# HGRN2 chunked recurrence: intra-chunk score matmuls, output accumulation and the carried state regrouped around PE row tiles

A Trainium2 kernel in Tile, reviewed for correctness before it was run.

## The reference

~~~python
import jax
import jax.numpy as jnp
from jax import lax
import numpy as np
D_MODEL = 1024
BATCH = 1
SEQ = 1024
DEPTH = 2
D_MIX = D_MODEL
GROUP_WIDTH = D_MIX // 4
MLA_V_DIM = 64
MLA_HEADS = GROUP_WIDTH // MLA_V_DIM
MLA_NOPE_DIM = 64
MLA_ROPE_DIM = 32
MLA_QK_DIM = MLA_NOPE_DIM + MLA_ROPE_DIM
MLA_Q_LORA = 3 * D_MODEL // 16
MLA_KV_LORA = D_MODEL // 8
ROPE_THETA = 10000.0
ATTN_BLOCK = 128
POOL_WINDOWS = (2, 4, 8, 16)
POOL_GROUP = GROUP_WIDTH // len(POOL_WINDOWS)
HGRN_DK = 64
HGRN_DV = 64
HGRN_HEADS = GROUP_WIDTH // HGRN_DV
HGRN_CHUNK = 128
CONV_CH = GROUP_WIDTH
CONV_K = 31
N_EXPERT_GROUPS = 4
EXPERTS_PER_GROUP = 8
N_EXPERTS = N_EXPERT_GROUPS * EXPERTS_PER_GROUP
TOP_K = 2
D_EXPERT = D_MODEL // 2
MOE_BLOCK = 128
EPS = 1e-6
IN_SIZES = (MLA_Q_LORA, MLA_KV_LORA, MLA_ROPE_DIM, GROUP_WIDTH,
            HGRN_HEADS * HGRN_DK, HGRN_HEADS * HGRN_DK, HGRN_HEADS * HGRN_DV, HGRN_HEADS * HGRN_DV,
            2 * CONV_CH)
IN_COLS = sum(IN_SIZES)
IN_OFFSETS = tuple(int(v) for v in np.cumsum(IN_SIZES)[:-1])
kernel_name = 'hybrid_parallel_heads_hmoe'
def rms_norm(x, g):
    xf = x.astype(jnp.float32)
    y = xf * lax.rsqrt(jnp.mean(xf * xf, axis=-1, keepdims=True) + EPS)
    return (y * g.astype(jnp.float32)).astype(x.dtype)
def layer_norm(x, g, b):
    xf = x.astype(jnp.float32)
    mu = jnp.mean(xf, axis=-1, keepdims=True)
    var = jnp.mean(jnp.square(xf - mu), axis=-1, keepdims=True)
    y = (xf - mu) * lax.rsqrt(var + EPS)
    return (y * g.astype(jnp.float32) + b.astype(jnp.float32)).astype(x.dtype)
def rope_tables(positions):
    half = MLA_ROPE_DIM // 2
    inv_freq = ROPE_THETA ** (-jnp.arange(half, dtype=jnp.float32) / half)
    ang = positions.astype(jnp.float32)[..., None] * inv_freq
    return jnp.cos(ang)[:, :, None, :], jnp.sin(ang)[:, :, None, :]
def apply_rope(x, cos, sin):
    x1, x2 = jnp.split(x, 2, axis=-1)
    cos = cos.astype(x.dtype)
    sin = sin.astype(x.dtype)
    return jnp.concatenate([x1 * cos - x2 * sin, x1 * sin + x2 * cos], axis=-1)
def causal_attention(q, k, v):
    B, S, H, Dq = q.shape
    nb = S // ATTN_BLOCK
    qb = q.reshape(B, nb, ATTN_BLOCK, H, Dq).transpose(1, 0, 2, 3, 4)
    starts = jnp.arange(nb, dtype=jnp.int32) * ATTN_BLOCK
    kpos = jnp.arange(S, dtype=jnp.int32)
    scale = MLA_QK_DIM ** -0.5
    def block(args):
        qi, st = args
        s = jnp.einsum('bqhd,bkhd->bhqk', qi, k).astype(jnp.float32) * scale
        qpos = st + jnp.arange(ATTN_BLOCK, dtype=jnp.int32)
        s = jnp.where(kpos[None, :] <= qpos[:, None], s, -1e30)
        p = jax.nn.softmax(s, axis=-1).astype(v.dtype)
        return jnp.einsum('bhqk,bkhd->bqhd', p, v)
    o = lax.map(block, (qb, starts))
    return o.transpose(1, 0, 2, 3, 4).reshape(B, S, H, v.shape[-1])
def mla_mixer(cq, ckv, krope, cos, sin, q_a_g, w_uq, kv_a_g, w_ukv, q_g, k_g):
    B, S, _ = cq.shape
    q = (rms_norm(cq, q_a_g) @ w_uq).reshape(B, S, MLA_HEADS, MLA_QK_DIM)
    kv = (rms_norm(ckv, kv_a_g) @ w_ukv).reshape(B, S, MLA_HEADS, MLA_NOPE_DIM + MLA_V_DIM)
    k_nope, v = jnp.split(kv, [MLA_NOPE_DIM], axis=-1)
    k_rope = jnp.broadcast_to(krope[:, :, None, :], (B, S, MLA_HEADS, MLA_ROPE_DIM))
    k = jnp.concatenate([k_nope, k_rope], axis=-1)
    q = rms_norm(q, q_g)
    k = rms_norm(k, k_g)
    q = jnp.concatenate([q[..., :MLA_NOPE_DIM], apply_rope(q[..., MLA_NOPE_DIM:], cos, sin)], axis=-1)
    k = jnp.concatenate([k[..., :MLA_NOPE_DIM], apply_rope(k[..., MLA_NOPE_DIM:], cos, sin)], axis=-1)
    o = causal_attention(q, k, v)
    return o.reshape(B, S, MLA_HEADS * MLA_V_DIM)
def pool_mixer(u, w_pool, scale):
    B, S, _ = u.shape
    uf = u.astype(jnp.float32).reshape(B, S, len(POOL_WINDOWS), POOL_GROUP)
    cs = jnp.cumsum(uf, axis=1)
    t1 = jnp.arange(1, S + 1, dtype=jnp.float32)
    outs = []
    for gi, w in enumerate(POOL_WINDOWS):
        csg = cs[:, :, gi]
        lag = jnp.pad(csg, ((0, 0), (w, 0), (0, 0)))[:, :S]
        mean = (csg - lag) / jnp.minimum(t1, w)[None, :, None]
        outs.append(mean - uf[:, :, gi])
    pooled = jnp.stack(outs, axis=2).astype(u.dtype)
    y = jnp.einsum('bsgc,gcd->bsgd', pooled, w_pool)
    return y.reshape(B, S, GROUP_WIDTH) * scale
def gated_recurrence_chunked(q, k, v, logf):
    B, S, H, DK = q.shape
    DV = v.shape[-1]
    nc = S // HGRN_CHUNK
    def to_chunks(a):
        return a.reshape(B, nc, HGRN_CHUNK, H, a.shape[-1]).transpose(1, 0, 3, 2, 4)
    causal = jnp.tril(jnp.ones((HGRN_CHUNK, HGRN_CHUNK), dtype=bool))
    def step(state, inp):
        qc, kc, vc, lc = inp
        b = jnp.cumsum(lc, axis=2)
        o_inter = jnp.einsum('bhtd,bhdv->bhtv', qc * jnp.exp(b), state)
        diff = b[:, :, :, None, :] - b[:, :, None, :, :]
        decay = jnp.exp(jnp.where(causal[:, :, None], diff, -jnp.inf))
        a = jnp.einsum('bhtd,bhtsd,bhsd->bhts', qc, decay, kc)
        o_intra = jnp.einsum('bhts,bhsv->bhtv', a, vc)
        b_last = b[:, :, -1:, :]
        new_state = jnp.exp(b_last[:, :, 0, :])[..., None] * state + \
            jnp.einsum('bhsd,bhsv->bhdv', kc * jnp.exp(b_last - b), vc)
        return new_state, o_inter + o_intra
    state0 = jnp.zeros((B, H, DK, DV), jnp.float32)
    _, o = lax.scan(step, state0, (to_chunks(q), to_chunks(k), to_chunks(v), to_chunks(logf)))
    return o.transpose(1, 0, 3, 2, 4).reshape(B, S, H, DV)
def hgrn2_mixer(hq, hf, hi, hg, lb, out_g):
    B, S, _ = hq.shape
    q = jax.nn.silu(hq.astype(jnp.float32)).reshape(B, S, HGRN_HEADS, HGRN_DK)
    zf = hf.astype(jnp.float32).reshape(B, S, HGRN_HEADS, HGRN_DK)
    lbh = lb.reshape(HGRN_HEADS, HGRN_DK)
    logf = jnp.logaddexp(jnp.log(lbh), jnp.log1p(-lbh) + jax.nn.log_sigmoid(zf))
    k = -jnp.expm1(logf)
    v = hi.astype(jnp.float32).reshape(B, S, HGRN_HEADS, HGRN_DV)
    o = gated_recurrence_chunked(q, k, v, logf)
    g = hg.astype(jnp.float32).reshape(B, S, HGRN_HEADS, HGRN_DV)
    o = rms_norm(o, out_g) * jax.nn.silu(g)
    return o.reshape(B, S, GROUP_WIDTH).astype(hq.dtype)
def conformer_conv_mixer(u2, dw_w, dw_b, ln_g, ln_b):
    a, gate = jnp.split(u2, 2, axis=-1)
    u = a * jax.nn.sigmoid(gate)
    u = lax.conv_general_dilated(
        u, dw_w[:, None, :].astype(u.dtype), window_strides=(1,), padding=[(CONV_K - 1, 0)],
        dimension_numbers=('NWC', 'WIO', 'NWC'), feature_group_count=CONV_CH) + dw_b
    u = layer_norm(u, ln_g, ln_b)
    return jax.nn.silu(u)
def token_mixer(h, cos, sin, lb, w_in, q_a_g, w_uq, kv_a_g, w_ukv, q_g, k_g, w_pool, pool_scale,
                hgrn_out_g, dw_w, dw_b, ln_g, ln_b, w_out):
    z = h @ w_in
    cq, ckv, krope, u_pool, hq, hf, hi, hg, u_conv = jnp.split(z, list(IN_OFFSETS), axis=-1)
    y_mla = mla_mixer(cq, ckv, krope, cos, sin, q_a_g, w_uq, kv_a_g, w_ukv, q_g, k_g)
    y_pool = pool_mixer(u_pool, w_pool, pool_scale)
    y_hgrn = hgrn2_mixer(hq, hf, hi, hg, lb, hgrn_out_g)
    y_conv = conformer_conv_mixer(u_conv, dw_w, dw_b, ln_g, ln_b)
    y = jnp.concatenate([y_mla, y_pool, y_hgrn, y_conv], axis=-1)
    return y @ w_out
def hierarchical_moe(h, rg_w, rg_b, re_w, re_b, w1, w3, w2):
    B, S, D = h.shape
    N = B * S
    xf = h.reshape(N, D)
    g_logits = (xf @ rg_w).astype(jnp.float32) + rg_b
    g_prob = jax.nn.softmax(g_logits, axis=-1)
    g_idx = jnp.argmax(g_logits, axis=-1).astype(jnp.int32)
    g_w = jnp.take_along_axis(g_prob, g_idx[:, None], axis=-1)
    e_logits = ((xf @ re_w).astype(jnp.float32) + re_b).reshape(N, N_EXPERT_GROUPS, EXPERTS_PER_GROUP)
    e_logits = jnp.take_along_axis(e_logits, g_idx[:, None, None], axis=1)[:, 0]
    top_l, top_i = lax.top_k(e_logits, TOP_K)
    e_w = jax.nn.softmax(top_l, axis=-1) * g_w
    expert_id = (g_idx[:, None] * EXPERTS_PER_GROUP + top_i).reshape(-1).astype(jnp.int32)
    weight = e_w.reshape(-1)
    token = jnp.repeat(jnp.arange(N, dtype=jnp.int32), TOP_K)
    A = N * TOP_K
    order = jnp.argsort(expert_id)
    e_sorted = expert_id[order]
    tok_sorted = token[order]
    w_sorted = weight[order]
    counts = jax.ops.segment_sum(jnp.ones((A,), jnp.int32), expert_id, num_segments=N_EXPERTS)
    start = jnp.cumsum(counts) - counts
    padded = (counts + MOE_BLOCK - 1) // MOE_BLOCK * MOE_BLOCK
    padded_end = jnp.cumsum(padded)
    padded_start = padded_end - padded
    dest = padded_start[e_sorted] + jnp.arange(A, dtype=jnp.int32) - start[e_sorted]
    n_rows = (-(-A // MOE_BLOCK) + N_EXPERTS) * MOE_BLOCK
    n_blocks = n_rows // MOE_BLOCK
    row_tok = jnp.full((n_rows,), N, jnp.int32).at[dest].set(tok_sorted)
    row_w = jnp.zeros((n_rows,), jnp.float32).at[dest].set(w_sorted)
    blk_start = jnp.arange(n_blocks, dtype=jnp.int32) * MOE_BLOCK
    blk_expert = jnp.minimum(jnp.searchsorted(padded_end, blk_start, side='right'), N_EXPERTS - 1)
    x_pad = jnp.concatenate([xf, jnp.zeros((1, D), xf.dtype)], axis=0)
    def run_block(args):
        toks, wts, e = args
        xb = x_pad[toks]
        hb = jax.nn.silu(xb @ w1[e]) * (xb @ w3[e])
        return (hb @ w2[e]) * wts[:, None].astype(xb.dtype)
    yb = lax.map(run_block, (row_tok.reshape(n_blocks, MOE_BLOCK), row_w.reshape(n_blocks, MOE_BLOCK), blk_expert))
    y = jnp.zeros((N + 1, D), h.dtype).at[row_tok].add(yb.reshape(n_rows, D).astype(h.dtype))
    return y[:N].reshape(B, S, D)
def setup_inputs(seed: int = 0) -> dict:
    key = jax.random.key(seed)
    ks = jax.random.split(key, 32)
    f32 = jnp.float32
    L, D = DEPTH, D_MODEL
    def nrm(k, shape, scale):
        return jax.random.normal(k, shape, f32) * scale
    def gain(k, shape):
        return 1.0 + 0.02 * jax.random.normal(k, shape, f32)
    return {
        'x': nrm(ks[0], (BATCH, SEQ, D), 1.0),
        'c': nrm(ks[1], (BATCH, D), 1.0),
        'positions': jnp.arange(SEQ, dtype=jnp.int32)[None, :] + jax.random.randint(ks[2], (BATCH, 1), 0, 4096, dtype=jnp.int32),
        'w_ada': nrm(ks[3], (L, D, 6 * D), 0.5 * D ** -0.5),
        'b_ada': nrm(ks[4], (L, 6 * D), 0.02),
        'norm1_g': gain(ks[5], (L, D)),
        'norm2_g': gain(ks[6], (L, D)),
        'w_in': nrm(ks[7], (L, D, IN_COLS), D ** -0.5),
        'q_a_norm_g': gain(ks[8], (L, MLA_Q_LORA)),
        'w_uq': nrm(ks[9], (L, MLA_Q_LORA, MLA_HEADS * MLA_QK_DIM), MLA_Q_LORA ** -0.5),
        'kv_a_norm_g': gain(ks[10], (L, MLA_KV_LORA)),
        'w_ukv': nrm(ks[11], (L, MLA_KV_LORA, MLA_HEADS * (MLA_NOPE_DIM + MLA_V_DIM)), MLA_KV_LORA ** -0.5),
        'q_norm_g': gain(ks[12], (L, MLA_QK_DIM)),
        'k_norm_g': gain(ks[13], (L, MLA_QK_DIM)),
        'w_pool': nrm(ks[14], (L, len(POOL_WINDOWS), POOL_GROUP, POOL_GROUP), POOL_GROUP ** -0.5),
        'pool_scale': 1.0 + 0.1 * jax.random.normal(ks[15], (L, GROUP_WIDTH), f32),
        'hgrn_lb_logits': nrm(ks[16], (DEPTH, HGRN_HEADS * HGRN_DK), 1.0),
        'hgrn_out_norm_g': gain(ks[17], (L, HGRN_DV)),
        'conv_dw_w': nrm(ks[18], (L, CONV_K, CONV_CH), CONV_K ** -0.5),
        'conv_dw_b': nrm(ks[19], (L, CONV_CH), 0.02),
        'conv_ln_g': gain(ks[20], (L, CONV_CH)),
        'conv_ln_b': nrm(ks[21], (L, CONV_CH), 0.02),
        'w_out': nrm(ks[22], (L, D_MIX, D), D_MIX ** -0.5),
        'router_group_w': nrm(ks[23], (L, D, N_EXPERT_GROUPS), D ** -0.5),
        'router_group_b': nrm(ks[24], (L, N_EXPERT_GROUPS), 0.01),
        'router_expert_w': nrm(ks[25], (L, D, N_EXPERTS), D ** -0.5),
        'router_expert_b': nrm(ks[26], (L, N_EXPERTS), 0.01),
        'w1': nrm(ks[27], (L, N_EXPERTS, D, D_EXPERT), D ** -0.5),
        'w3': nrm(ks[28], (L, N_EXPERTS, D, D_EXPERT), D ** -0.5),
        'w2': nrm(ks[29], (L, N_EXPERTS, D_EXPERT, D), D_EXPERT ** -0.5),
    }
def reference(x, c, positions, w_ada, b_ada, norm1_g, norm2_g, w_in, q_a_norm_g, w_uq, kv_a_norm_g, w_ukv,
              q_norm_g, k_norm_g, w_pool, pool_scale, hgrn_lb_logits, hgrn_out_norm_g, conv_dw_w, conv_dw_b,
              conv_ln_g, conv_ln_b, w_out, router_group_w, router_group_b, router_expert_w, router_expert_b,
              w1, w3, w2):
    cos, sin = rope_tables(positions)
    lb_cum = jnp.cumsum(jax.nn.softmax(hgrn_lb_logits.astype(jnp.float32), axis=0), axis=0)
    lower_bounds = lb_cum - lb_cum[0:1]
    c_act = jax.nn.silu(c)
    for l in range(DEPTH):
        mod = (c_act @ w_ada[l] + b_ada[l])[:, None, :]
        sh1, sc1, g1, sh2, sc2, g2 = jnp.split(mod, 6, axis=-1)
        h = rms_norm(x, norm1_g[l]) * (1 + sc1) + sh1
        x = x + g1 * token_mixer(h, cos, sin, lower_bounds[l], w_in[l], q_a_norm_g[l], w_uq[l], kv_a_norm_g[l],
                                 w_ukv[l], q_norm_g[l], k_norm_g[l], w_pool[l], pool_scale[l], hgrn_out_norm_g[l],
                                 conv_dw_w[l], conv_dw_b[l], conv_ln_g[l], conv_ln_b[l], w_out[l])
        h = rms_norm(x, norm2_g[l]) * (1 + sc2) + sh2
        x = x + g2 * hierarchical_moe(h, router_group_w[l], router_group_b[l], router_expert_w[l],
                                      router_expert_b[l], w1[l], w3[l], w2[l])
    return x
_drawn_inputs = setup_inputs
def setup_inputs(seed=0):
    import zlib
    import numpy as np
    out = dict(_drawn_inputs(seed))
    spreads = {}
    factors = {'norm1_g': 5.495,
     'norm2_g': 3.164,
     'q_a_norm_g': 8.0,
     'kv_a_norm_g': 8.0,
     'q_norm_g': 8.0,
     'k_norm_g': 8.0,
     'hgrn_lb_logits': 3.436,
     'hgrn_out_norm_g': 8.0,
     'conv_dw_b': 6.476,
     'conv_ln_g': 27.343,
     'conv_ln_b': 25.124,
     'router_group_b': 8.0,
     'router_expert_b': 6.909}
    for name, (base, spread) in spreads.items():
        noise = np.random.default_rng([zlib.crc32(name.encode()), seed]).standard_normal(out[name].shape)
        drawn = base * np.exp(spread * noise) if base else spread * noise
        out[name] = jnp.asarray(drawn.astype(out[name].dtype))
    for name, factor in factors.items():
        out[name] = (out[name] * factor).astype(out[name].dtype)
    return out
~~~

## The kernel before

This version failed with a data race:

~~~text
PsumBankConflict: PSUM bank conflict (core 0): PE WRITE(ms_442_2219) and the earlier PE WRITE(ms_442_2219) both use PSUM bank 0, partitions 0-31, and nothing orders them: the earlier instruction is PE instruction #1213 and engine PE is only synchronized with PE instructions through #1191. PSUM collision: two Tensor Engine matmuls from different row tiles (stationary operands at SBUF partitions 0 and 64, tiling mode 64x128) write the same PSUM bank quadrant (partitions 0-127 and 0-127) without ordering. The PE array runs different row tiles of one tiling mode concurrently; on trn2 this is NRT error 1004 (PSUM_COLLISION) at 4 or more fp32 columns per matmul and silently wrong sums at 1-2 columns. Order the two with a semaphore wait, or put them on different banks. (neuron-cc's scheduler fences such pairs, in a pass concourse does not run; Tile serializes the accesses to each PSUM bank.)
Prior Instruction I-2220 :  PE Matmult wait:S[DVE_49]>=274 out=[dt.float32@ms_442_2219_set:[[512, 128], [1, 64]]] in=[dt.float32@hE_441_2213_set+64:[[1024, 64], [1, 64]], dt.float32@hE_441_2213_set:[[1024, 64], [1, 128]]] start_tensor_calc=True stop_tensor_calc=True tile_size=(64, 128) tile_position=(0, 0) 
[cut]
~~~

Parts that the change does not touch are left out, as marked.

~~~python
import math
from contextlib import ExitStack
import numpy as np
import concourse.bass as bass
import concourse.tile as tile
from concourse import bass_utils, mybir
from concourse.masks import make_identity
from concourse._compat import with_exitstack
F32 = mybir.dt.float32
F32R = mybir.dt.float32r
BF16 = mybir.dt.bfloat16
I32 = mybir.dt.int32
U32 = mybir.dt.uint32
U8 = mybir.dt.uint8
AF = mybir.ActivationFunctionType
ALU = mybir.AluOpType
AX = mybir.AxisListType
PSUM = bass.MemoryType.PSUM
DRAM = bass.MemoryType.DRAM
P = 128
S = 1024
D = 1024
L = 2
NT = S // P
KT = D // P
NE = 32
FE = 512
EPS = 1e-6
NEG = -1e30
HALF = 512
TPH = HALF // P
LEVELS = (128, 64, 32, 16, 8, 4, 2)
BIG = float(1 << 20)
MAXOVER = 16
@with_exitstack
def hybrid_parallel_heads_hmoe(ctx: ExitStack, tc: tile.TileContext, d, out, dbg=None):
    nc = tc.nc
    counter = [0]
    def new(pool, shape, dt, tag, bufs=None):
        counter[0] += 1
        kw = {} if bufs is None else {"bufs": bufs}
        return pool.tile(shape, dt, tag=tag, name=f"{tag}_{counter[0]}", **kw)
    def dump(name, ap):
        if dbg is not None and name in dbg:
            nc.sync.dma_start(dbg[name], ap)
    cp = ctx.enter_context(tc.tile_pool(name="const", bufs=1, side="left"))
    dp = ctx.enter_context(tc.tile_pool(name="dram", bufs=1, space=DRAM))
    pp = ctx.enter_context(tc.tile_pool(name="psum", bufs=2, space=PSUM))
    class Pool:
        def __init__(self, name, side):
            self.cm = tc.tile_pool(name=name, bufs=1, side=side, reuse_waits="tile")
            self.p = self.cm.__enter__()
        def close(self):
            self.cm.__exit__(None, None, None)
    def mmt():
        return new(pp, [P, 512], F32, "mm", 4)
    def tpt():
        return new(pp, [P, 512], F32, "tp", 2)
    def mst():
        return new(pp, [P, 512], F32, "ms", 2)
    def ctile(shape, dt, tag):
        return new(cp, shape, dt, tag)
    ident = ctile([P, P], F32, "ident")
    make_identity(nc, ident)
    identb = ctile([P, P], BF16, "identb")
    nc.vector.tensor_copy(identb, ident)
    onesb = ctile([P, P], BF16, "onesb")
    nc.vector.memset(onesb, 1.0)
    tri = ctile([P, P], F32, "tri")
    strib = ctile([P, P], BF16, "strib")
    cmaskb = ctile([P, P], BF16, "cmaskb")
    lmask = ctile([P, len(LEVELS), 64], U8, "lmask")
    hsel = ctile([P, 2], F32, "hsel")
    io128 = ctile([P, P], F32, "io128")
    io256 = ctile([P, 256], F32, "io256")
    tokid = ctile([P, NT], F32, "tokid")
    mhalf = ctile([P, 32], F32, "mhalf")
    nc.vector.memset(mhalf, -0.5)
    poolc = ctile([P, 2, 16], F32, "poolc")
    poolw = ctile([P, 2], F32, "poolw")
    cos = ctile([P, NT, 16], F32, "cos")
    sin = ctile([P, NT, 16], F32, "sin")
    cT = ctile([P, KT], F32, "cT")
    AT = ctile([P, TPH, 4, P], F32, "AT")
    nc.gpsimd.memset(AT, 0.0)
    with tc.tile_pool(name="setup", bufs=1) as sp:
        tmp = new(sp, [P, P], F32, "tmpm")
        nc.vector.memset(tmp, 1.0)
        nc.gpsimd.affine_select(out=tri, in_=tmp, pattern=[[1, P]], compare_op=ALU.is_ge, fill=0.0, base=0, channel_multiplier=-1)
        tm2 = new(sp, [P, P], F32, "tmpm2")
        nc.gpsimd.affine_select(out=tm2, in_=tmp, pattern=[[1, P]], compare_op=ALU.is_gt, fill=0.0, base=0, channel_multiplier=-1)
        nc.vector.tensor_copy(strib, tm2)
        tm3 = new(sp, [P, P], F32, "tmpm3")
        nc.vector.memset(tm3, 0.0)
        nc.gpsimd.affine_select(out=tm3, in_=tm3, pattern=[[-1, P]], compare_op=ALU.is_ge, fill=NEG, base=0, channel_multiplier=1)
        nc.vector.tensor_copy(cmaskb, tm3)
        for i, B in enumerate(LEVELS):
            h = B // 2
            tm4 = new(sp, [P, 64], F32, "tmpm4", 2)
            v = tm4.rearrange("p (n r) -> p n r", r=h)
            nc.gpsimd.memset(tm4, 1.0)
            nc.gpsimd.affine_select(out=v, in_=v, pattern=[[-B, P // B], [0, h]], compare_op=ALU.is_ge, fill=0.0, base=0, channel_multiplier=1)
            nc.gpsimd.affine_select(out=v, in_=v, pattern=[[B, P // B], [0, h]], compare_op=ALU.is_ge, fill=0.0, base=h - 1, channel_multiplier=-1)
            nc.vector.tensor_copy(lmask[:, i, :], tm4)
        nc.vector.memset(hsel, 0.0)
        nc.vector.memset(hsel[0:64, 0:1], 1.0)
        nc.vector.memset(hsel[64:128, 1:2], 1.0)
        ii = new(sp, [P, 256], I32, "ii")
        nc.gpsimd.iota(ii, pattern=[[1, 256]], base=0, channel_multiplier=0)
        nc.vector.tensor_copy(io256, ii)
        nc.vector.tensor_copy(io128, ii[:, :P])
        i2 = new(sp, [P, NT], I32, "i2")
        nc.gpsimd.iota(i2, pattern=[[P, NT]], base=0, channel_multiplier=1)
        nc.vector.tensor_copy(tokid, i2)
        t1 = new(sp, [P, 16], F32, "t1")
        nc.vector.tensor_scalar(t1, io256[:, :16], 1.0, None, op0=ALU.add)
        for b in range(2):
            for r in range(2):
                w = float(2 ** (1 + 2 * b + r))
                sl = slice(64 * r, 64 * r + 64)
                nc.vector.memset(poolw[sl, b : b + 1], 1.0 / w)
                nc.vector.tensor_scalar(poolc[sl, b, :], t1[sl, :], w, None, op0=ALU.min)
        nc.vector.reciprocal(poolc, poolc)
        p32 = new(sp, [P, NT, 2], I32, "p32")
        with nc.allow_non_contiguous_dma(reason="positions, once"):
            nc.sync.dma_start(p32, d["positions"].bitcast(I32).rearrange("b (t p two) -> p (b t) two", p=P, two=2))
        pf = new(sp, [P, NT], F32, "pf")
        nc.vector.tensor_copy(pf, p32[:, :, 0])
        inv = new(sp, [P, 16], F32, "inv")
        freq = np.float32(10000.0) ** (-np.arange(16, dtype=np.float32) / np.float32(16))
        for j in range(16):
            nc.vector.memset(inv[:, j : j + 1], float(freq[j]))
        ang = new(sp, [P, NT, 16], F32, "ang")
        nc.vector.tensor_tensor(
            ang, pf.unsqueeze(2).to_broadcast([P, NT, 16]), inv.unsqueeze(1).to_broadcast([P, NT, 16]), op=ALU.mult
        )
        magic = 12582912.0
        nn = new(sp, [P, NT, 16], F32, "nn")
        nc.vector.tensor_scalar(nn, ang, 1.0 / (2 * math.pi), magic, op0=ALU.mult, op1=ALU.add)
        nc.vector.tensor_scalar(nn, nn, magic, None, op0=ALU.subtract)
        c1 = 6.28125
        c2 = float(np.float32(np.float64(2 * math.pi - c1) - np.float64(2 * math.pi - c1) % 2.0**-21))
        c3 = 2 * math.pi - c1 - c2
        for c in (c1, c2, c3):
            nc.vector.scalar_tensor_tensor(ang, nn, -c, ang, op0=ALU.mult, op1=ALU.add)
        lim = 3.1415925
        rc = new(sp, [P, NT, 16], F32, "rc")
        nc.vector.tensor_scalar(rc, ang, math.pi / 2, None, op0=ALU.add)
        wr = new(sp, [P, NT, 16], F32, "wr")
        nc.vector.tensor_scalar(wr, rc, math.pi, -2 * math.pi, op0=ALU.is_gt, op1=ALU.mult)
        nc.vector.tensor_tensor(rc, rc, wr, op=ALU.add)
        for a, o in ((ang, sin), (rc, cos)):
            nc.vector.tensor_scalar(a, a, lim, -lim, op0=ALU.min, op1=ALU.max)
            nc.scalar.activation(o, a, AF.Sin)
        cr = new(sp, [P, KT], F32, "cr")
        with nc.allow_non_contiguous_dma(reason="conditioning vector, once"):
# ... lines 157 to 159 left out
    dump("sin", sin)
    lbt = ctile([P, 2, 5], F32, "lbt")
    with tc.tile_pool(name="setup2", bufs=1) as sp:
        lg = new(sp, [P, 2, 2], F32, "lg")
# ... lines 164 to 193 left out
    def split(pool, raw, shape, tag, bufs):
        H = new(pool, shape, F32R, tag + "H", bufs)
# ... lines 196 to 199 left out
    def mm3(ps, a, b, first, last):
        nc.tensor.matmul(ps, a[0], b[0], start=first, stop=False)
        nc.tensor.matmul(ps, a[0], b[1], start=False, stop=False)
        nc.tensor.matmul(ps, a[1], b[0], start=False, stop=last)
    def small(pool, w, tag, bufs=2):
        return new(pool, [P, w], F32, tag, bufs)
# ... lines 206 to 210 left out
    def modulation(l, pool):
# ... lines 212 to 214 left out
        for g in range(6):
            ps = mst()
            for k in range(KT):
                w = new(pool, [P, D], F32, "wada", 3)
# ... lines 219 to 229 left out
    def modulation_columns(l):
        t = ctile([P, 2, KT], F32, f"mc{l}")
        A1 = ctile([P, KT], F32, f"A1_{l}")
        g1 = ctile([P, KT], F32, f"g1_{l}")
        with nc.allow_non_contiguous_dma(reason="8 KB of shift and scale"):
            nc.sync.dma_start(t, md[l][0, 0 : 2 * D].rearrange("(s k p) -> p s k", p=P, s=2))
# ... lines 236 to 259 left out
    def mixer(l):
        A1, sh1 = modulation_columns(l)
        LY = Pool(f"LY{l}", "left")
        LZ = Pool(f"LZ{l}", "left")
# ... lines 264 to 298 left out
        hT = {}
        def norm_half(hf):
            xs = []
            for t in range(TPH):
                i = hf * TPH + t
                if l == 0:
                    x = new(r1, [P, D], F32, "cx", TPH)
# ... lines 306 to 312 left out
            for k in range(KT):
                ps = tpt()
                for t in range(TPH):
                    nc.tensor.transpose(ps[:, t * P : (t + 1) * P], xs[t][:, k * P : (k + 1) * P], ident)
                f = new(r1, [P, HALF], F32, "hf", 2)
                nc.scalar.activation(f, ps, AF.Identity, scale=A1[:, k : k + 1], bias=sh1[:, k : k + 1])
                hT[k] = split(r1, f, [P, HALF], f"hT{k}", 1)
        def chunk(c0, C, feature, evac):
            n = (C // P) if feature else TPH
            W = HALF if feature else C
# ... lines 323 to 326 left out
            for kp in range(KT // 2):
# ... lines 328 to 331 left out
                H = new(r1, [P, 2, 512], F32R, "wH", 2)
# ... lines 333 to 335 left out
                for j in order:
                    for kk in range(2):
                        k = kp * 2 + kk
                        sl = slice(j * P, (j + 1) * P)
                        if feature:
                            mm3(ps[j][:, :W], (H[:, kk, sl], Lo[:, kk, sl]), hT[k], k == 0, k == KT - 1)
# ... lines 342 to 345 left out
        st = {}
        def conv_in(hf):
            sg = new(lz, [P, 2, HALF], F32, "cA", 1)
            def evac(j, ps):
                if j >= 2:
                    nc.scalar.activation(sg[:, j - 2, :], ps, AF.Sigmoid)
                else:
                    nc.vector.tensor_tensor(u[:, j, 30 + hf * HALF : 30 + (hf + 1) * HALF], ps, sg[:, j, :], op=ALU.mult)
            chunk(1632, 512, True, evac)
        def pool_in(hf):
            def evac(j, ps):
                nc.scalar.activation(pu[:, j, 16 + hf * HALF : 16 + (hf + 1) * HALF], ps, AF.Copy)
            chunk(352, 256, True, evac)
        def mla_in(hf):
            def evac(j, ps):
                nc.scalar.activation(zm[:, hf * TPH + j, :], ps[:, :352], AF.Copy)
            chunk(0, 352, False, evac)
        def hq_in(hf):
            q = new(lz, [P, 2, HALF], F32, "hq", 1)
            k = new(lz, [P, 2, HALF], F32, "hk", 1)
# ... lines 366 to 368 left out
            def evac(j, ps):
                if j < 2:
                    nc.scalar.activation(q[:, j, :], ps, AF.Silu)
                else:
# ... lines 373 to 375 left out
                    nc.vector.tensor_scalar(nz[:, b, :], ps, 0.0, -1.0, op0=ALU.max, op1=ALU.mult)
            chunk(608, 512, True, evac)
        def hv_in(hf):
            v = new(lz, [P, TPH, 256], F32, "hv", 1)
            sg = new(lz, [P, TPH, 256], F32, "hsg", 1)
            st["hv"] = (v, sg)
            def evac(j, ps):
                nc.scalar.activation(v[:, j, :], ps[:, :256], AF.Copy)
                nc.scalar.activation(sg[:, j, :], ps[:, 256:512], AF.Silu)
            chunk(1120, 512, False, evac)
        def conv_taps(hf):
            acc = yT["conv"]
            for b in range(2):
                o = acc[:, b, hf * HALF : (hf + 1) * HALF]
                for j in range(31):
                    s = u[:, b, hf * HALF + j : hf * HALF + j + HALF]
                    if j == 0:
                        nc.vector.tensor_scalar(o, s, cw[:, b, 0:1], cv[:, 0, b : b + 1], op0=ALU.mult, op1=ALU.add)
                    else:
                        nc.vector.scalar_tensor_tensor(o, s, cw[:, b, j : j + 1], o, op0=ALU.mult, op1=ALU.add)
        def conv_norm(hf):
            acc = yT["conv"]
            xh = new(lz, [P, TPH, 256], F32, "cA", 1)
            st6 = new(lz, [P, TPH, 6], F32, "cst", 1)
            mv = new(lz, [P, TPH, 2], F32, "cmv", 1)
            for t in range(TPH):
                c = hf * HALF + t * P
                ps = tpt()
                for b in range(2):
# ... lines 405 to 413 left out
            for b in range(2):
# ... lines 415 to 417 left out
                nc.scalar.activation(
                    acc[:, b, hf * HALF : (hf + 1) * HALF], ps, AF.Silu, scale=cv[:, 1, b : b + 1], bias=cv[:, 2, b : b + 1]
                )
        def pool_mix(r2):
            N = S + 15
            for b in range(2):
# ... lines 424 to 427 left out
                for w in ((2, 4) if b == 0 else (2, 4, 8, 16)):
                    rows = slice(64, P) if w in (4, 16) and w == 2 ** (2 + 2 * b) else slice(0, P)
                    a = new(r2, [P, N], F32, "plA", 2)
                    nc.gpsimd.tensor_tensor(a[rows, lo:], prev[rows, lo:], prev[rows, lo - sh : N - sh], op=ALU.add)
                    for r in range(2):
                        if w != 2 ** (1 + 2 * b + r):
                            continue
                        sl = slice(64 * r, 64 * r + 64)
                        nc.vector.scalar_tensor_tensor(m[sl, :], a[sl, 15:], poolw[sl, b : b + 1], pu[sl, b, 16:], op0=ALU.mult, op1=ALU.subtract)
                        nc.vector.tensor_tensor(tail[sl, :], a[sl, 15:31], poolc[sl, b, :], op=ALU.mult)
                        nc.vector.tensor_tensor(m[sl, 0:16], tail[sl, :], pu[sl, b, 16:32], op=ALU.subtract)
                    prev, sh, lo = a, w, 2 * w - 1
                for hf in range(2):
                    ps = tpt()
                    nc.tensor.matmul(ps, wp[:, b, :], m[:, hf * HALF : (hf + 1) * HALF], start=True, stop=True)
                    nc.scalar.activation(pu[:, b, 16 + hf * HALF : 16 + (hf + 1) * HALF], ps, AF.Copy, scale=psc[:, b : b + 1])
        def hgrn(hf):
            q, k, zmin, nz = st["hq"]
            v, sg = st["hv"]
            nc.vector.tensor_tensor(nz, nz, zmin, op=ALU.add)
            nc.scalar.activation(nz, nz, AF.Exp)
            nc.scalar.activation(nz, nz, AF.Ln, bias=1.0)
            nc.vector.tensor_tensor(zmin, zmin, nz, op=ALU.subtract)
            lf = zmin
            if l > 0:
                for b in range(2):
                    nc.vector.tensor_scalar(k[:, b, :], k[:, b, :], lbt[:, b, 0:1], None, op0=ALU.mult)
                    nc.vector.tensor_scalar(nz[:, b, :], lf[:, b, :], lbt[:, b, 3:4], None, op0=ALU.add)
                    nc.vector.tensor_scalar(lf[:, b, :], lf[:, b, :], lbt[:, b, 2:3], lbt[:, b, 1:2], op0=ALU.add, op1=ALU.max)
                nc.vector.scalar_tensor_tensor(nz, nz, -1.0, nz, op0=ALU.mult, op1=ALU.min)
                nc.scalar.activation(nz, nz, AF.Exp)
                nc.scalar.activation(nz, nz, AF.Ln, bias=1.0)
                nc.vector.tensor_tensor(lf, lf, nz, op=ALU.add)
            lT = new(lz, [P, 2, TPH, P], F32, "hT3", 1)
            bb = new(lz, [P, 2, HALF], F32, "hb", 1)
            for b in range(2):
                ps = tpt()
                for c in range(TPH):
                    nc.tensor.transpose(ps[:, c * P : (c + 1) * P], lf[:, b, c * P : (c + 1) * P], ident)
                nc.scalar.activation(lT[:, b].rearrange("p c h -> p (c h)"), ps, AF.Copy)
                pb = mst()
                for c in range(TPH):
                    nc.tensor.matmul(pb[:, c * P : (c + 1) * P], lT[:, b, c, :], tri, start=True, stop=True)
                nc.vector.tensor_copy(bb[:, b, :], pb)
            if hf == 0:
                dump(f"b{l}", bb)
            b4 = bb.rearrange("p b (c t) -> p (b c) t", t=P)
            e1 = new(lz, [P, 2, HALF], F32, "hE", 2)
            qe = new(lz, [P, 2, HALF], F32, "hqe", 1)
            nc.scalar.activation(e1, bb, AF.Exp)
            nc.vector.tensor_tensor(qe, q, e1, op=ALU.mult)
            ebl = new(lz, [P, 2, TPH], F32, "hebl", 1)
            nc.vector.tensor_copy(ebl.rearrange("p b c -> p (b c)"), e1.rearrange("p b (c t) -> p (b c) t", t=P)[:, :, P - 1])
            e2 = new(lz, [P, 2, HALF], F32, "hE", 2)
            e2v = e2.rearrange("p b (c t) -> p (b c) t", t=P)
            nc.vector.tensor_tensor(e2v, b4[:, :, P - 1 : P].to_broadcast([P, 2 * TPH, P]), b4, op=ALU.subtract)
            nc.scalar.activation(e2, e2, AF.Exp)
            nc.vector.tensor_tensor(e2, e2, k, op=ALU.mult)
            kT = new(lz, [P, 2, TPH, P], F32, "hT3", 1)
            for b in range(2):
                ps = tpt()
                for c in range(TPH):
                    nc.tensor.transpose(ps[:, c * P : (c + 1) * P], e2[:, b, c * P : (c + 1) * P], ident)
                nc.scalar.activation(kT[:, b].rearrange("p c h -> p (c h)"), ps, AF.Copy)
            pr = new(lz, [P, 2, HALF], F32, "hE", 2)
            nc.vector.tensor_tensor(pr, q, k, op=ALU.mult)
            dg = new(lz, [P, TPH, 4], F32, "hdg", 1)
            ps = tpt()
            for c in range(TPH):
                for b in range(2):
                    nc.tensor.matmul(ps[:, c * 4 + b * 2 : c * 4 + b * 2 + 2], pr[:, b, c * P : (c + 1) * P], hsel, start=True, stop=True)
            nc.vector.tensor_copy(dg.rearrange("p c h -> p (c h)"), ps[:, : 4 * TPH])
            for lv, B in enumerate(LEVELS):
                h = B // 2
                X = new(lz, [P, 2, HALF], F32, "hE", 2)
                xv = X.rearrange("p b (n t) -> p (b n) t", t=B)
                bv = bb.rearrange("p b (n t) -> p (b n) t", t=B)
                nb = 2 * HALF // B
                mid = bv[:, :, h - 1 : h].to_broadcast([P, nb, h])
                nc.vector.tensor_tensor(xv[:, :, :h], mid, bv[:, :, :h], op=ALU.subtract)
                nc.vector.tensor_tensor(xv[:, :, h:], bv[:, :, h:], mid, op=ALU.subtract)
                nc.scalar.activation(X, X, AF.Exp)
                kv = k.rearrange("p b (n t) -> p (b n) t", t=B)
                qv = q.rearrange("p b (n t) -> p (b n) t", t=B)
                nc.vector.tensor_tensor(xv[:, :, :h], xv[:, :, :h], kv[:, :, :h], op=ALU.mult)
                nc.vector.tensor_tensor(xv[:, :, h:], xv[:, :, h:], qv[:, :, h:], op=ALU.mult)
                for c2 in range(TPH // 2):
                    G = mst()
                    gv = G.rearrange("p (c h t) -> p c h t", c=2, h=4)
                    for c in range(2):
                        cc = (c2 * 2 + c) * P
                        for hh in range(4):
                            r = slice(64 * (hh % 2), 64 * (hh % 2) + 64)
                            xc = X[r, hh // 2, cc : cc + P]
                            nc.tensor.matmul(
                                gv[:, c, hh, :], xc, xc.rearrange("p (n t) -> p n t", t=B)[:, :, h:], start=True, stop=True
                            )
                    av = AT[:, c2 * 2 : c2 * 2 + 2].rearrange("p c h (n t) -> p (c h) n t", t=B)[:, :, :, h:]
                    m = lmask[:, lv, :].rearrange("p (n t) -> p n t", t=h).unsqueeze(1).to_broadcast([P, 8, P // B, h])
                    nc.vector.copy_predicated(av, m, G.rearrange("p (c n t) -> p c n t", c=8, t=h))
            o = new(lz, [P, TPH, 4, 64], F32, "ho", 1)
            for c in range(TPH):
                ps = mst()
                Sp = st.get("S")
                for hh in range(4):
                    r = slice(64 * (hh % 2), 64 * (hh % 2) + 64)
                    po = ps[:, hh * 64 : hh * 64 + 64]
                    nc.tensor.matmul(po, AT[:, c, hh, :], v[:, c, hh * 64 : hh * 64 + 64], start=True, stop=Sp is None)
                    if Sp is not None:
                        nc.tensor.matmul(po, qe[r, hh // 2, c * P : (c + 1) * P], Sp[r, hh // 2, :], start=False, stop=True)
                for hh in range(4):
                    nc.vector.scalar_tensor_tensor(
                        o[:, c, hh, :], v[:, c, hh * 64 : hh * 64 + 64], dg[:, c, hh : hh + 1], ps[:, hh * 64 : hh * 64 + 64], op0=ALU.mult, op1=ALU.add
                    )
                if hf == 1 and c == TPH - 1:
                    break
                pu_ = mst()
                for hh in range(4):
                    r = slice(64 * (hh % 2), 64 * (hh % 2) + 64)
                    b = hh // 2
                    nc.tensor.matmul(
                        pu_[r, b * 64 : b * 64 + 64], kT[:, b, c, r], v[:, c, hh * 64 : hh * 64 + 64], start=True, stop=True
                    )
                Sn = new(lz, [P, 2, 64], F32, "hS", 2)
                for b in range(2):
                    if Sp is None:
                        nc.vector.tensor_copy(Sn[:, b, :], pu_[:, b * 64 : b * 64 + 64])
                    else:
                        nc.vector.scalar_tensor_tensor(
                            Sn[:, b, :], Sp[:, b, :], ebl[:, b, c : c + 1], pu_[:, b * 64 : b * 64 + 64], op0=ALU.mult, op1=ALU.add
                        )
                st["S"] = Sn
            o2 = o.rearrange("p c h e -> p (c h) e")
            sq = new(lz, [P, 4 * TPH, 64], F32, "hE", 2)
            nc.scalar.activation(sq, o2, AF.Square)
            ss = small(lz, 4 * TPH, "hss")
            nc.vector.tensor_reduce(ss, sq, axis=AX.X, op=ALU.add)
            nc.vector.tensor_scalar(ss, ss, 1.0 / 64, EPS, op0=ALU.mult, op1=ALU.add)
            r = rsq(lz, ss, 4 * TPH, "hrs")
            nc.vector.tensor_tensor(o2, o2, r.unsqueeze(2).to_broadcast([P, 4 * TPH, 64]), op=ALU.mult)
            nc.vector.tensor_tensor(o2, o2, sg.rearrange("p c (h e) -> p (c h) e", e=64), op=ALU.mult)
            of = o.rearrange("p c h e -> p c (h e)")
            for b in range(2):
                ps = tpt()
                for c in range(TPH):
                    nc.tensor.transpose(ps[:, c * P : (c + 1) * P], of[:, c, b * P : (b + 1) * P], ident)
                nc.scalar.activation(yT["hgrn"][:, b, hf * HALF : (hf + 1) * HALF], ps, AF.Copy, scale=og)
        norm_half(0)
        hq_in(0)
        hv_in(0)
        conv_in(0)
        mla_in(0)
        pool_in(0)
        norm_half(1)
        conv_in(1)
        mla_in(1)
        pool_in(1)
        hgrn(0)
        hq_in(1)
        hv_in(1)
        conv_taps(0)
        conv_norm(0)
        hgrn(1)
        conv_taps(1)
        conv_norm(1)
        R1.close()
        LZ.close()
        R2 = Pool(f"R2{l}", "right")
        r2 = R2.p
        pool_mix(r2)
        wq = new(r2, [P, 2, 384], F32, "wq")
        nc.sync.dma_start(wq[:, 0, :], d["w_uq"][l, 0:P, :])
        nc.sync.dma_start(wq[0:64, 1, :], d["w_uq"][l, P:192, :])
        wqH = new(r2, [P, 2, 384], F32R, "wqH")
        wqL = new(r2, [P, 2, 384], F32R, "wqL")
        for a, n in ((0, P), (1, 64)):
            nc.scalar.activation(wqH[:n, a, :], wq[:n, a, :], AF.Copy)
            nc.vector.tensor_tensor(wqL[:n, a, :], wq[:n, a, :], wqH.bitcast(F32)[:n, a, :], op=ALU.subtract)
        wk = new(r2, [P, 512], F32, "wk")
        nc.sync.dma_start(wk, d["w_ukv"][l])
        wkH, wkL = split(r2, wk, [P, 512], "wk", 1)
        ga = new(r2, [P, 3], F32, "ga")
        with nc.allow_non_contiguous_dma(reason="small weights by channel"):
            nc.sync.dma_start(ga[:, 0:1], d["q_a_norm_g"][l, 0:P].rearrange("(p o) -> p o", o=1))
            nc.sync.dma_start(ga[0:64, 1:2], d["q_a_norm_g"][l, P:192].rearrange("(p o) -> p o", o=1))
            nc.sync.dma_start(ga[:, 2:3], d["kv_a_norm_g"][l].rearrange("(p o) -> p o", o=1))
        qkg = new(r2, [P, 2, 96], F32, "qkg")
        nc.gpsimd.dma_start(qkg[:, 0, :], d["q_norm_g"][l].partition_broadcast(P))
        nc.gpsimd.dma_start(qkg[:, 1, :], d["k_norm_g"][l].partition_broadcast(P))
        kH = new(r2, [96, 4, S], F32R, "kH")
        kL = new(r2, [96, 4, S], F32R, "kL")
        v = new(r2, [P, NT, 256], F32, "v")
        ssa = new(r2, [P, NT, 3], F32, "ssa")
        for i in range(NT):
            for a, (lo, hi) in enumerate(((0, 192), (192, 320), (320, 352))):
                jk = new(r2, [P, 192], F32, "jk", 2)
                nc.scalar.activation(jk[:, : hi - lo], zm[:, i, lo:hi], AF.Square, accum_out=ssa[:, i, a : a + 1])
        ra = new(r2, [P, NT, 2], F32, "ra")
        nc.vector.tensor_scalar(ra[:, :, 0], ssa[:, :, 0], 1.0 / 192, EPS, op0=ALU.mult, op1=ALU.add)
        nc.vector.tensor_scalar(ra[:, :, 1], ssa[:, :, 1], 1.0 / 128, EPS, op0=ALU.mult, op1=ALU.add)
        nc.gpsimd.tensor_tensor(ra.rearrange("p i a -> p (i a)"), ra.rearrange("p i a -> p (i a)"), mhalf[:, : 2 * NT], op=ALU.pow)
# ... lines 629 to 635 left out
        for i in range(NT):
# ... lines 637 to 647 left out
            pq = mmt()
            mm3(pq[:, :384], (ctH[:, 0, :], ctL[:, 0, :]), (wqH[:, 0, :], wqL[:, 0, :]), True, False)
            mm3(pq[:, :384], (ctH[:64, 1, :], ctL[:64, 1, :]), (wqH[:64, 1, :], wqL[:64, 1, :]), False, True)
            pk = mmt()
            mm3(pk, (ctH[:, 2, :], ctL[:, 2, :]), (wkH, wkL), True, True)
            pkv = pk.rearrange("p (h e) -> p h e", e=128)
            pqv = pq[:, :384].rearrange("p (h e) -> p h e", e=96)
# ... lines 655 to 703 left out
            np_ = len(pieces)
            po = mst()
            rs = small(r2, 4, "rs")
            for h in range(4):
                hs = slice(h * P, (h + 1) * P)
                pss = []
                mx = small(r2, 2, "mx", 4)
                for a, (c, w) in enumerate(pieces):
                    ps = mmt()
                    pss.append(ps)
                    last = a == np_ - 1
                    mm3(ps[:, :w], (qH[:, hs], qL[:, hs]), (kH[:, h, c : c + w], kL[:, h, c : c + w]), True, not last)
                    if last:
                        nc.tensor.matmul(ps[:, w - P : w], identb, cmaskb, start=False, stop=True)
                    nc.vector.tensor_reduce(mx[:, a : a + 1], ps[:, :w], axis=AX.X, op=ALU.max)
                nm = small(r2, 1, "nm", 4)
# ... lines 720 to 729 left out
                for a, (c, w) in enumerate(pieces):
# ... lines 731 to 738 left out
                    for j in range(w // P):
                        kb = c // P + j
                        nc.tensor.matmul(
                            po[:, h * 64 : h * 64 + 64], pT[:, j * P : (j + 1) * P], v[:, kb, h * 64 : h * 64 + 64], start=(kb == 0), stop=(kb == i)
                        )
            ot = new(r2, [P, 4, 64], F32, "ot", 2)
            nc.vector.tensor_tensor(
                ot, po[:, :256].rearrange("p (h e) -> p h e", e=64), rs.unsqueeze(2).to_broadcast([P, 4, 64]), op=ALU.mult
            )
            of = ot.rearrange("p h e -> p (h e)")
# ... lines 749 to 753 left out
        for n in part:
            for i in range(NT):
                if dbg is not None and f"y{n}{l}" in dbg:
                    nc.sync.dma_start(dbg[f"y{n}{l}"][:, :, i * P : (i + 1) * P], part[n](i))
        return LY, part
    def project(l, ys, ringA):
        LW = Pool(f"LW{l}", "left")
# ... lines 761 to 787 left out
        for i in range(NT):
# ... lines 789 to 794 left out
            for n in range(2):
                cs = slice(n * 512, (n + 1) * 512)
                ps = mmt()
                for k in range(KT):
# ... lines 799 to 809 left out
            for b in range(2):
# ... lines 811 to 814 left out
                nc.scalar.activation(hT[:, b * 4 : b * 4 + 4, :].rearrange("p k t -> p (k t)"), pt, AF.Copy)
            pl = mst()
            for k in range(KT):
                nc.tensor.matmul(pl[:, :36], hT[:, k, :], rw[:, k, :], start=(k == 0), stop=(k == KT - 1))
# ... lines 819 to 859 left out
            E = new(lw, [P, 2, 32], F32, "E", 2)
# ... lines 861 to 863 left out
            nc.vector.tensor_tensor(Eb, E[:, 0, :], E[:, 1, :], op=ALU.add)
            pc = mst()
            nc.tensor.matmul(pc[:, 0:32], strib, Eb, start=True, stop=True)
            nc.tensor.matmul(pc[:, 32:64], onesb, Eb, start=True, stop=True)
            pos = new(lw, [P, 32], F32, "pos", 2)
            nc.vector.tensor_tensor(pos, pc[:, 0:32], cnt, op=ALU.add)
# ... lines 870 to 888 left out
            for a in range(2):
                nc.vector.tensor_scalar(vv[:, a : a + 1], tokid[:, i : i + 1], float(1 + a * S), None, op0=ALU.add)
            pT = mst()
            for a in range(2):
                oh = new(lw, [P, P], F32, "oh", 2)
# ... lines 894 to 937 left out
    RA, RB = 2, 9
    def experts(l, ringA, gidx, sidx, ovi, pre):
        LM = Pool(f"LM{l}", "left")
# ... lines 941 to 953 left out
        def body(xg, weights, sid, tag):
            xH = new(lm, [P, KT, P], F32R, "xH", 2)
            xL = new(lm, [P, KT, P], F32R, "xL", 2)
            for b in range(2):
                pt = tpt()
                for j in range(4):
                    k = b * 4 + j
                    nc.tensor.transpose(pt[:, j * P : (j + 1) * P], xg[:, k * P : (k + 1) * P], ident)
                sl = (slice(None), slice(b * 4, b * 4 + 4))
                nc.scalar.activation(xH[sl].rearrange("p k t -> p (k t)"), pt, AF.Copy)
                nc.vector.tensor_tensor(xL[sl].rearrange("p k t -> p (k t)"), pt, xH.bitcast(F32)[sl].rearrange("p k t -> p (k t)"), op=ALU.subtract)
            ph = [mmt(), mmt()]
            for b in range(2):
                for m in range(2):
                    raw = weights(m * 2 + b)
                    wH, wL = split(lm, raw, [P, 2048], "ew", 2)
                    for j in range(4):
                        k = b * 4 + j
                        cs = slice(j * 512, (j + 1) * 512)
                        mm3(ph[m], (xH[:, k, :], xL[:, k, :]), (wH[:, cs], wL[:, cs]), k == 0, k == KT - 1)
            sh = new(lm, [P, FE], F32, "esh", 2)
# ... lines 975 to 980 left out
            nc.scalar.activation(hT.rearrange("p k t -> p (k t)"), pt, AF.Copy)
            py = [mst(), mst()]
            for b in range(2):
                raw = weights(4 + b)
# ... lines 985 to 992 left out
            nc.gpsimd.indirect_dma_start(
                out=yd[l][:, :], out_offset=bass.IndirectOffsetOnAxis(ap=sid, axis=0), in_=y, in_offset=None,
                bounds_check=2 * S - 1, oob_is_err=False,
            )
        pre = list(pre)
        for e in range(NE):
            xg = xgs[e % 2]
            nc.gpsimd.indirect_dma_start(
                out=xg, out_offset=None, in_=hd[l][:, :], in_offset=bass.IndirectOffsetOnAxis(ap=gidx[:, e : e + 1], axis=0),
                bounds_check=S - 1, oob_is_err=False,
            )
            tiles = {}
# ... lines 1005 to 1008 left out
        with tc.For_i(0, n, 1) as j:
# ... lines 1010 to 1016 left out
            nc.gpsimd.indirect_dma_start(
                out=xg, out_offset=None, in_=hd[l][:, :], in_offset=bass.IndirectOffsetOnAxis(ap=ix[:, 0:1], axis=0),
                bounds_check=S - 1, oob_is_err=False,
            )
            def weights(part):
                raw = new(lm, [P, 2048], F32, f"rb{RA + part}")
                wload(raw, l, er, part, True)
                return raw
            body(xg, weights, ix[:, 1:2], "o")
        LM.close()
    def wload(raw, l, e, part, dyn=False):
        name = "w1" if part < 2 else "w3" if part < 4 else "w2"
        src = d[name][l, bass.ds(e, 1), :, :] if dyn else d[name][l, e : e + 1, :, :]
# ... lines 1030 to 1041 left out
    for l in range(L):
        LY, ys = mixer(l)
        RGA = Pool(f"RGA{l}", "right")
# ... lines 1045 to 1053 left out
    FN = Pool("FN", "left")
# ... lines 1055 to 1058 left out
_INS = [
# ... lines 1060 to 1064 left out
_OUTS = [((1, 1024, 1024), "float32")]
def kernel(**inputs):
# ... lines 1067 to 1070 left out
    from concourse.bass_utils import run_bass_kernel_spmd as _run
    nc = _bacc.Bacc("TRN2", target_bir_lowering=False, num_devices=1)
    arrays, args = {}, {}
    for name in _INS:
# ... lines 1075 to 1078 left out
        args[name] = nc.dram_tensor(f"in_{name}_dram", a.shape, _mybir.dt.from_np(a.dtype), kind="ExternalInput").ap()
    outs = []
    for i, (shape, dtype) in enumerate(_OUTS):
        dt = _mybir.dt.from_np(_np.dtype(dtype))
        outs.append(nc.dram_tensor(f"out_{i}_dram", shape, dt, kind="ExternalOutput").ap())
# ... lines 1084 to 1089 left out
~~~

## The change

The change keeps matmuls from different 64-row tiles of the PE array out of a shared PSUM bank. The per-level score products are grouped by head parity, so each `G` bank receives operands from one partition half only. The carried state becomes a block-diagonal [128, 128] matrix per head pair, held in two persistent tiles zeroed once. The inter-chunk output can then use full 128-row matmuls.

~~~diff
--- before.py
+++ after.py
@@ -82,8 +82,11 @@
     sin = ctile([P, NT, 16], F32, "sin")
     cT = ctile([P, KT], F32, "cT")
     AT = ctile([P, TPH, 4, P], F32, "AT")
     nc.gpsimd.memset(AT, 0.0)
+    states = [ctile([P, 2, P], F32, f"state{a}") for a in range(2)]
+    for s_ in states:
+        nc.gpsimd.memset(s_, 0.0)
     with tc.tile_pool(name="setup", bufs=1) as sp:
         tmp = new(sp, [P, P], F32, "tmpm")
         nc.vector.memset(tmp, 1.0)
         nc.gpsimd.affine_select(out=tri, in_=tmp, pattern=[[1, P]], compare_op=ALU.is_ge, fill=0.0, base=0, channel_multiplier=-1)
@@ -510,53 +513,47 @@
                 kv = k.rearrange("p b (n t) -> p (b n) t", t=B)
                 qv = q.rearrange("p b (n t) -> p (b n) t", t=B)
                 nc.vector.tensor_tensor(xv[:, :, :h], xv[:, :, :h], kv[:, :, :h], op=ALU.mult)
                 nc.vector.tensor_tensor(xv[:, :, h:], xv[:, :, h:], qv[:, :, h:], op=ALU.mult)
-                for c2 in range(TPH // 2):
+                for par in range(2):
+                    r = slice(64 * par, 64 * par + 64)
                     G = mst()
-                    gv = G.rearrange("p (c h t) -> p c h t", c=2, h=4)
-                    for c in range(2):
-                        cc = (c2 * 2 + c) * P
-                        for hh in range(4):
-                            r = slice(64 * (hh % 2), 64 * (hh % 2) + 64)
-                            xc = X[r, hh // 2, cc : cc + P]
-                            nc.tensor.matmul(
-                                gv[:, c, hh, :], xc, xc.rearrange("p (n t) -> p n t", t=B)[:, :, h:], start=True, stop=True
-                            )
-                    av = AT[:, c2 * 2 : c2 * 2 + 2].rearrange("p c h (n t) -> p (c h) n t", t=B)[:, :, :, h:]
+                    gv = G.rearrange("p (c b t) -> p c b t", c=TPH, b=2)
+                    for c in range(TPH):
+                        for b in range(2):
+                            xc = X[r, b, c * P : (c + 1) * P]
+                            nc.tensor.matmul(gv[:, c, b, :], xc, xc.rearrange("p (n t) -> p n t", t=B)[:, :, h:], start=True, stop=True)
+                    av = AT.rearrange("p c (b r) (n t) -> p r (c b) n t", r=2, t=B)[:, par, :, :, h:]
                     m = lmask[:, lv, :].rearrange("p (n t) -> p n t", t=h).unsqueeze(1).to_broadcast([P, 8, P // B, h])
                     nc.vector.copy_predicated(av, m, G.rearrange("p (c n t) -> p c n t", c=8, t=h))
             o = new(lz, [P, TPH, 4, 64], F32, "ho", 1)
             for c in range(TPH):
                 ps = mst()
                 Sp = st.get("S")
-                for hh in range(4):
-                    r = slice(64 * (hh % 2), 64 * (hh % 2) + 64)
-                    po = ps[:, hh * 64 : hh * 64 + 64]
-                    nc.tensor.matmul(po, AT[:, c, hh, :], v[:, c, hh * 64 : hh * 64 + 64], start=True, stop=Sp is None)
+                for b in range(2):
                     if Sp is not None:
-                        nc.tensor.matmul(po, qe[r, hh // 2, c * P : (c + 1) * P], Sp[r, hh // 2, :], start=False, stop=True)
+                        nc.tensor.matmul(ps[:, b * P : (b + 1) * P], qe[:, b, c * P : (c + 1) * P], Sp[:, b, :], start=True, stop=False)
+                    for hh in (2 * b, 2 * b + 1):
+                        vs = slice(hh * 64, hh * 64 + 64)
+                        nc.tensor.matmul(ps[:, vs], AT[:, c, hh, :], v[:, c, vs], start=Sp is None, stop=Sp is None or hh % 2 == 1)
                 for hh in range(4):
                     nc.vector.scalar_tensor_tensor(
                         o[:, c, hh, :], v[:, c, hh * 64 : hh * 64 + 64], dg[:, c, hh : hh + 1], ps[:, hh * 64 : hh * 64 + 64], op0=ALU.mult, op1=ALU.add
                     )
                 if hf == 1 and c == TPH - 1:
                     break
-                pu_ = mst()
+                pn = mst()
+                for b in range(2):
+                    nc.tensor.matmul(pn[:, b * P : (b + 1) * P], kT[:, b, c, :], v[:, c, b * P : (b + 1) * P], start=True, stop=True)
+                Sn = states[(hf * TPH + c) % 2]
                 for hh in range(4):
                     r = slice(64 * (hh % 2), 64 * (hh % 2) + 64)
                     b = hh // 2
-                    nc.tensor.matmul(
-                        pu_[r, b * 64 : b * 64 + 64], kT[:, b, c, r], v[:, c, hh * 64 : hh * 64 + 64], start=True, stop=True
-                    )
-                Sn = new(lz, [P, 2, 64], F32, "hS", 2)
-                for b in range(2):
+                    new_, add = Sn[r, b, r], pn[r, hh * 64 : hh * 64 + 64]
                     if Sp is None:
-                        nc.vector.tensor_copy(Sn[:, b, :], pu_[:, b * 64 : b * 64 + 64])
+                        nc.vector.tensor_copy(new_, add)
                     else:
-                        nc.vector.scalar_tensor_tensor(
-                            Sn[:, b, :], Sp[:, b, :], ebl[:, b, c : c + 1], pu_[:, b * 64 : b * 64 + 64], op0=ALU.mult, op1=ALU.add
-                        )
+                        nc.vector.scalar_tensor_tensor(new_, Sp[r, b, r], ebl[r, b, c : c + 1], add, op0=ALU.mult, op1=ALU.add)
                 st["S"] = Sn
             o2 = o.rearrange("p c h e -> p (c h) e")
             sq = new(lz, [P, 4 * TPH, 64], F32, "hE", 2)
             nc.scalar.activation(sq, o2, AF.Square)
~~~

## The check

The check is the build for the chip, then a run in the instruction-level simulator with its race detector on. The run must end, and the outputs must be finite and agree with the reference within bounds. The ways it can end:

A. it passes
B. a data race: two accesses to the same memory (SBUF, PSUM or DRAM) that nothing orders, a PSUM bank conflict among them
C. a semaphore race: a wait that different increments can meet, or an increment or clear that is not ordered with a wait and can change what the wait sees
D. deadlock or hang: instructions wait on each other for ever, whether the build finds the cycle, the simulator stops, or the run times out
E. NaN or inf turns up in an output or on the way
F. wrong values: finite, but they differ from the reference by more than the check allows
G. a read of memory that was never written or still holds another tile's data, or an access out of bounds
H. the build refuses the kernel: no space, an operand or instruction that the hardware rules do not allow, or a check of the builder such as low-precision accumulation
I. the chip stops the program with an error

## The review, before the run

**Row tiles against `G` banks (the reported fault).** `r = slice(64 * par, 64 * par + 64)` is now fixed for all eight matmuls into one `G`. They come from row tile 0 or row tile 64, never both. The two parities hold separate "ms" slots, and a slot pads to a bank (mm 4 + tp 2 + ms 2 = 8 banks).

When a parity-1 bank is next used for parity 0, the new tile's first matmul waits for the old tile's `copy_predicated`. That instruction waited for the old tile's last matmul. PE to DVE to PE orders the pair.

**Remaining 64-row matmuls.** The output and state matmuls contract over all 128 partitions. `ctH[:64, 1, :]` in the MLA projection is 64 rows but always starts at partition 0, so it has no partner at 64. No second mixed-row bank is visible.

**Index map.** `gv` orders columns as (c, b, t) with 4·2·64 = 512. `AT.rearrange("p c (b r) (n t) -> p r (c b) n t", r=2, t=B)[:, par, :, :, h:]` picks head 2b+par. Strides c = 512 and b = 256 merge into one dimension of step 256, count 8. The mask and `G` views are also [P, 8, 128/B, h].

The destination no longer merges the head and block dimensions, since 256 ≠ 128. It needs three free dimensions, which should fit the instruction; this is a small build risk.

**PSUM accumulation.** With a state, `qe × Sp` starts columns b·128..b·128+127. Both `AT` matmuls then add with `start=False`. The b=1 start clears the whole bank's written bits, as the Trainium skill's "PSUM — Partial Sum Buffer" page describes. By then the b=0 columns are complete, and accesses to one bank of one tensor keep their order.

Without a state, each 64-column group starts and stops alone. The `hh % 2 == 1` stop closes a group on a sub-range of its start. The attention mask matmul `ps[:, w - P : w]` already does the same.

**State algebra.** `Sn[r, b, r]` writes only the diagonal 64×64 blocks. The off-diagonal blocks stay zero from `nc.gpsimd.memset(s_, 0.0)`, so the 128-row contraction adds exact zeros for the other head. `pn[r, hh * 64 : hh * 64 + 64]` selects rows of parity hh%2 and columns b·128 + 64·(hh%2), which is the right block. The unused cross blocks are finite and never read.

**State reuse.** Updates run with index 0 to 6, alternating the two tiles. At hf=1, c=0 the write goes to tile 0 and reads tile 1, left by index 3. Overwriting a tile at index i must follow the PE reads made at step i−1, a dependency Tile tracks on the tile. In layer 1 `st = {}` resets, the first update is a copy over the diagonal, and the zeros survive. No uninitialised read follows.

**Vector operands.** `Sp`, `ebl`, `pn` and `Sn` share the same start partition, 0 or 64. Each instruction has at most one PSUM input.

**Slots.** `X` has two readers per level as before, with two "hE" buffers. `ps` and `pn` alternate in "ms", each freed by vector work that does not need the next slot. No wait cycle appears.

**SBUF space.** Each state tile is 2·128·4 = 1024 bytes per partition, so the constant pool grows by 2 KiB for the whole kernel. Removing "hS" (2·512 bytes) returns 1 KiB, and only while LZ is open. The mixer phase grows by about 1 KiB while LZ is open and by 2 KiB after it closes; projection and experts grow by 2 KiB. Shared tags such as "cA" and "hE" suggest the space was budgeted, and the slack cannot be read from the lines shown.

**Least trusted place.** The larger constant pool against that unknown slack comes first. After it come the phases past the first `hgrn(0)`, which the failing run never reached: attention, routing, indirect DMA and the dynamic loop. The change does not alter their code.

Chances: A 63%, B 9%, C 2%, D 3%, E 2%, F 8%, G 3%, H 9%, I 1%.

Forecast: A

## The result

The version passed the check.

## Why

**Which matmuls share a `G` bank.** The earlier run decides this point. It failed because matmuls with stationary operands at SBUF partitions 0 and 64 wrote one bank, and PE was "only synchronized with PE instructions through #1191". The prior instruction in that message reads its moving operand as one run of 64 columns starting at column 64. That matches level B=128, c=0, hh=0 in the old loop, where hh=1 follows at partition 64 into the same `G`.

In the new loop `r = slice(64 * par, 64 * par + 64)` is fixed outside `G = mst()`. All eight matmuls of a `G` therefore come from one row tile, and eight outputs of 64 columns fill the 512. Grouping by `b` instead of `par` would have put partitions 0 and 64 back into one bank and restored the conflict.

**A bank passing from one parity to the other.** "ms" has two slots of one bank each. A later tile in a slot waits for `copy_predicated` on the earlier tile, and that instruction waited for the earlier tile's matmuls. The order runs PE to DVE to PE, which is the wait that the old hh=0 and hh=1 pair lacked.

**The output accumulation.** With a state, `qe` times `Sp` writes 128 columns with `start=True, stop=False`. The two `AT` matmuls then carry `start=Sp is None`, which is false, so they add. As the Trainium skill's "PSUM — Partial Sum Buffer" page states, a starting matmul clears the written bits of the whole bank in the quadrants it writes.

The order inside each `b` therefore matters. Two starting `AT` matmuls followed by the 128-wide state product would have lost hh=2b: the second start clears its bits, and the product then overwrites instead of adding. The start at b=1 also clears bits for b=0, but those columns are already complete.

**The block-diagonal state.** Only `Sn[r, b, r]` is written, so the off-diagonal 64×64 blocks keep the zeros of `nc.gpsimd.memset(s_, 0.0)`. Without the memset, the 128-row contraction would read memory never written. Copying the whole of `pn` would have leaked cross-head products into the output.

**Which state tile is read and which is written.** The index `(hf * TPH + c) % 2` gives 0, 1, 0, 1 in the first half and 0, 1, 0 in the second, where the `break` drops the last chunk. At the start of the second half `Sp` is tile 1 and `Sn` is tile 0, so no update writes the tile it reads. In the second layer `st = {}` makes `Sp` None. The first update then copies over tile 0's diagonal, and tile 1 is rewritten before it is read again.

**Shapes and space.** The `AT` view selects head 2b+par with c and b merged at step 256 and count 8, matching the mask and `G`. The build accepted this view and the extra 2 KiB per partition of constants.

**What the evidence does not settle.** The old run stopped inside the score loop, so whether the old 64-row `qe` products in `ps` would have been reported too is not run. No run keeps only one of the two rewrites. The pass shows no error figures, so the margin to the bounds is unknown.

## On a chip

By the tool message, the same mixed-row-tile fault on trn2 would be error 1004, since each of these score matmuls writes 64 fp32 columns, and the code now keeps each `G` to one row tile. The Trainium skill's "ScalarE: Activation LUTs" page gives measured `exp` errors of up to 165 ULP; whether the simulator reproduces them is not shown, so the numeric margin of the many exponentials is open. No chip run is shown.

## The review in hindsight

The review was right. The deciding step was tracing both cases of the reported conflict. Within a tile, the eight matmuls "come from row tile 0 or row tile 64, never both"; across tiles, "PE to DVE to PE orders the pair". It also looked for the remaining 64-row matmuls in the printed lines rather than stopping at the one the tool named.

The state section closed its doubts with counted indices, including the half boundary and the second layer. It left two build doubts open, the three-dimensional `AT` destination and the SBUF slack. The printed lines could not decide the slack, and the chance of 9% for H reflects that.

One phrase is loose: "`X` has two readers per level as before". `X` feeds sixteen matmuls per level, eight for each of two `G` tiles. The conclusion does not depend on it.

## What to carry to other kernels

When matmuls contract over 64 rows, list for every PSUM bank which SBUF partition each stationary operand starts at. Operands at 0 and 64 in one tiling mode must not meet in the same PSUM bank quadrant without a wait or an explicit drain between them, and program order on PE alone did not count as one. When small products are merged into a block-diagonal one, check that the off-diagonal blocks are zeroed before the first read and not written afterwards, and that the matmul of an accumulation that has the start flag comes first and the others follow without it, since a start clears the written bits of the whole bank in the quadrants it writes.
